# A change to a kernel

A Trainium2 kernel in raw Bass. Each change is traced through the code before it is run; then its result is given, and at the end why.

## The inputs

From the reference program:

~~~python
D_MODEL = 1024
BATCH = 1
SEQ = 1024
DEPTH = 1
DEC_BATCH = 8
DEC_SEQ = 1
PAST_LEN = 2048
PAGE_SIZE = 128
HEAD_DIM = 64
ATTN_WIDTH = D_MODEL // 2
N_HEADS = ATTN_WIDTH // HEAD_DIM
N_KV_HEADS = 2
Q_PER_KV = N_HEADS // N_KV_HEADS
KV_WIDTH = N_KV_HEADS * HEAD_DIM
WINDOW = 128
ROPE_THETA = 10000.0
LRU_WIDTH = D_MODEL - ATTN_WIDTH
LRU_HEADS = 8
LRU_BLOCK = LRU_WIDTH // LRU_HEADS
CONV_WIDTH = 4
LRU_C = 8.0
IN_WIDTH = ATTN_WIDTH + 2 * KV_WIDTH + 2 * LRU_WIDTH
SPLITS = [ATTN_WIDTH, ATTN_WIDTH + KV_WIDTH, ATTN_WIDTH + 2 * KV_WIDTH, ATTN_WIDTH + 2 * KV_WIDTH + LRU_WIDTH]
N_GROUPS = 4
EXPERTS_PER_GROUP = 8
TOP_K = 2
D_EXPERT = D_MODEL // 4
EPS = 1e-6
NEG_INF = -1e30
kernel_name = "hymba_rglru_swa_sink_hmoe_step"
~~~

The reference program's inputs, by name, type and shape:

~~~text
x_prompt: float32 [1, 1024, 1024]
x_sample: float32 [8, 1, 1024]
cache_k_win: float32 [1, 8, 128, 2, 64]
cache_v_win: float32 [1, 8, 128, 2, 64]
state_conv: float32 [1, 8, 3, 512]
state_lru_h: float32 [1, 8, 512]
ln1_g: float32 [1, 1024]
w_in: float32 [1, 1024, 1792]
w_conv: float32 [1, 4, 512]
b_conv: float32 [1, 512]
w_rg_a: float32 [1, 8, 64, 64]
b_rg_a: float32 [1, 512]
w_rg_x: float32 [1, 8, 64, 64]
b_rg_x: float32 [1, 512]
lru_lambda: float32 [1, 512]
attn_sinks: float32 [1, 8]
gn_attn: float32 [1, 512]
gn_lru: float32 [1, 512]
w_out: float32 [1, 1024, 1024]
ln2_g: float32 [1, 1024]
w_router_grp: float32 [1, 1024, 4]
b_router_grp: float32 [1, 4]
w_router_exp: float32 [1, 1024, 32]
b_router_exp: float32 [1, 32]
w_exp_gate: float32 [1, 4, 8, 1024, 256]
w_exp_up: float32 [1, 4, 8, 1024, 256]
w_exp_down: float32 [1, 4, 8, 256, 1024]
final_g: float32 [1024]
~~~

## The kernel

This version passes the check below. Parts that the changes do not touch are left out, as marked.

~~~python
from contextlib import ExitStack
import numpy as np
import concourse.bass as bass
from concourse import mybir
F32 = mybir.dt.float32
BF16 = mybir.dt.bfloat16
I32 = mybir.dt.int32
U32 = mybir.dt.uint32
ALU = mybir.AluOpType
ACT = mybir.ActivationFunctionType
AX_X = mybir.AxisListType.X
ds = bass.ds
P = 128
D_MODEL = 1024
KD = D_MODEL // P
SEQ = 1024
NDEC = 8
TOKENS = SEQ + NDEC
NPT = SEQ // P
NT = NPT + 1
HEAD_DIM = 64
N_HEADS = 8
N_KV = 2
WINDOW = 128
# ... lines 25 to 30 stand in the diff
CHUNK = TOKENS // 3
PAST_LEN = 2048
# ... lines 33 to 42 left out
EPS = 1e-6
# ... lines 44 to 48 left out
C_N = 41
O_XS, O_HS, O_XL, O_HL, O_N = 0, 8, 16, 19, 20
K_ID, K_UP, K_MASK, K_CS, K_THR, K_IE, K_IV, K_VALID = 0, 128, 256, 1280, 1856, 1864, 1896, 1912
K_N = 1912 + NT
class Count:
    def __init__(self):
        self.base, self.n = 0, 0
    def up(self):
        self.n += 1
        return 1
    def now(self):
        return self.base + self.n
    def at(self, base):
        self.base, self.n = base, 0
def build(nc, a):
# ... lines 64 to 67 left out
    with ExitStack() as ctx:
        def sb(name, shape, dt=F32):
            return ctx.enter_context(nc.sbuf_tensor(name, shape, dt))
        def sem(name):
            return ctx.enter_context(nc.semaphore(name))
        class Region:
            def __init__(self, name, words):
                self.t, self.words, self.at = sb(name, [P, words]), words, 0
            def cut(self, *shape):
                n = int(np.prod(shape))
                v = self.t[:, self.at:self.at + n]
                self.at += n
                assert self.at <= self.words, (self.at, self.words)
                if len(shape) == 2:
                    v = v.rearrange("p (a b) -> p a b", a=shape[0])
                if len(shape) == 3:
                    v = v.rearrange("p (a b c) -> p a b c", a=shape[0], b=shape[1])
                return v
            def phase(self, at=0):
                self.at = at
        PS = ctx.enter_context(nc.psum_tensor("PS", [P, 8, 512], F32))
        cst = sb("cst", [P, K_N])
        ones = sb("ones", [P, P])
        mhalf = sb("mhalf", [P, 1])
        warm = sb("warm", [P, 1])
        g1 = sb("g1", [P, KD])
        gna = sb("gna", [P, NFT])
        sinkb = sb("sinkb", [P, N_HEADS])
        sinkc = sb("sinkc", [N_HEADS, 1])
        chp = sb("chp", [P, NFT, C_N])
# ... lines 98 to 102 left out
        ssx, varx, rsx, ssa, ssl, val, ral, ss2, var2, rs2 = (stat[:, i, :] for i in range(10))
# ... lines 104 to 106 left out
        xin = sb("xin", [P, 2, D_MODEL])
        rot = sb("rot", [P, 2, ATTN + KV])
        smo = sb("smo", [P, NFT, O_N])
        ident = cst[:, K_ID:K_ID + P]
        upper = cst[:, K_UP:K_UP + P]
        RA = Region("RA", KD * NT * P)
        xT_all = RA.cut(KD, NT * P)
        RA.phase()
        x2_all = RA.cut(NT, D_MODEL)
        RB = Region("RB", KD * NT * P)
        mT_all = RB.cut(KD, NT * P)
        RB.phase(NFT * NT * P)
# ... lines 119 to 124 stand in the diff
        wxy1 = RC.cut(KD, 2 * P)
        RC.phase()
        wout = RC.cut(KD, D_MODEL)
        KQ = KD * QKV // D_MODEL
        RC.phase()
        wexp1 = RC.cut(WXP)
        RE = Region("RE", 9900)
        wxy0 = RE.cut(KD, 2 * P)
        wgate = RE.cut(2, 2 * P)
        v_all = RE.cut(NT + 1, KV)
        kT_all = RE.cut((NT + 1) * P)
        rbc = RE.cut(NT * P)
        kTs = RE.cut(NDEC, P)
        Vs = RE.cut(NDEC, P)
# ... lines 139 to 145 stand in the diff
        wxy = [wxy0, wxy1]
        RB.phase()
        wexp2 = RB.cut(WXP)
# ... lines 149 to 158 stand in the diff
        dsink = RD.cut(N_HEADS)
        es = RD.cut(N_HEADS)
        den = RD.cut(N_HEADS)
        rinv = RD.cut(N_HEADS)
        RD.phase()
        xlb = RD.cut(CONV - 1 + TOKENS)
# ... lines 165 to 177 left out
        saS = xin[:, 0, :]
# ... lines 179 to 220 left out
        junk = sb("junk", [P, D_MODEL], BF16)
# ... lines 222 to 230 left out
        par_in = sem("par_in")
# ... lines 232 to 234 left out
        wqkv_in = [sem("wqkv_in0"), sem("wqkv_in1")]
        mem0 = sem("mem0")
        x_sq = sem("x_sq")
        x_var = sem("x_var")
# ... lines 239 to 245 stand in the diff
        es_ok = sem("es_ok")
        qkv_ps = sem("qkv_ps")
        u_ok = sem("u_ok")
        v_ok = sem("v_ok")
        pt_ps = sem("pt_ps")
        pta_ok = sem("pta_ok")
        ptd_ok = sem("ptd_ok")
# ... lines 253 to 264 stand in the diff
        rbc_ps = sem("rbc_ps")
        rbc_ok = sem("rbc_ok")
# ... lines 267 to 272 left out
        gate_ok = sem("gate_ok")
        s_ok = sem("s_ok")
# ... lines 275 to 281 left out
        sqb_ok = sem("sqb_ok")
# ... lines 283 to 308 left out
        ss2_ok = sem("ss2_ok")
# ... lines 310 to 341 left out
        yoa_ok = sem("yoa_ok")
# ... lines 343 to 346 left out
        ss3_ok = sem("ss3_ok")
# ... lines 348 to 351 left out
        dve_done = sem("dve_done")
# ... lines 353 to 356 left out
        x_in = [sem("x_in0"), sem("x_in1")]
# ... lines 358 to 366 left out
        block = ctx.enter_context(nc.Block())
        def unit(j, i):
# ... lines 369 to 374 stand in the diff
        def _(sp):
            def load_x(t, p, rows, sems):
                sp.dma_start(xin[0:rows, p, :], a["x"][ds(t * P, rows), :]).then_inc(sems[p], 16)
            load_x(0, 0, P, x_in)
            sp.dma_start(cst[:, 0:K_MASK], a["cst"][:, 0:K_MASK]).then_inc(id_in, 16)
            sp.dma_start(g1[:, :], a["g1"]).then_inc(g1_in, 16)
            sp.dma_start(wqkv[:, 0:KD // 2, :], a["wqkv"][:, 0:KD // 2, :]).then_inc(wqkv_in[0], 16)
            sp.dma_start(wqkv[:, KD // 2:, :], a["wqkv"][:, KD // 2:, :]).then_inc(wqkv_in[1], 16)
            sp.dma_start(cst[:, K_MASK:], a["cst"][:, K_MASK:]).then_inc(cst_in, 16)
            sp.dma_start(sinkb[:, :], a["sinks"].partition_broadcast(P)).then_inc(sinks_in, 16)
            load_x(1, 1, P, x_in)
            for dst, name in ((gna[:, :], "gna"), (sinkc[:, :], "sinkc"), (chp[:, :, :], "chp"),
                              (wr[:, :, :], "wr"), (payload[:, :, :], "payload"), (kTs, "kTs"), (Vs, "Vs")):
                sp.dma_start(dst, a[name]).then_inc(par_in, 16)
            sp.dma_start(brb[:, :], a["b_router"].partition_broadcast(P)).then_inc(par_in, 16)
# ... lines 390 to 404 stand in the diff
            for f in range(2):
                load_wxy(f, f)
            sp.wait_ge(rot_ok, NT)
            sp.wait_ge(v_ok, NT)
            sp.dma_start(a["p_k"], rot[:, 1, ATTN:]).then_inc(kwin_out, 16)
            sp.dma_start(a["p_v"], v_all[:, NPT, :]).then_inc(kwin_out, 16)
            sp.dma_start(a["s_k"][:, WINDOW - 1, :], rot[0:NDEC, 0, ATTN:]).then_inc(kwin_out, 16)
            sp.dma_start(a["s_v"][:, WINDOW - 1, :], v_all[0:NDEC, NT, :]).then_inc(kwin_out, 16)
            sp.dma_start(vnew, v_all[0:NDEC, NT, :]).then_inc(vnew_out, 16)
            sp.wait_ge(vnew_out, 16)
            sp.wait_ge(par_in, 16 * 8)
# ... lines 416 to 423 left out
                load_wxy(2 + p, p)
            sp.wait_ge(yg_ps, 3 * NFT)
# ... lines 426 to 432 stand in the diff
            load_x(1, 1, P, x_in2)
            sp.dma_start(gfb, a["gf"].partition_broadcast(P)).then_inc(gf_in, 16)
            sp.wait_ge(sa_pv, NDEC)
# ... lines 436 to 475 left out
            def load_y(t):
                rows = rows_of(t)
                sp.dma_start(yp[0:rows, t % 4, :], ypair[2 * t * P:2 * t * P + 2 * rows, :]
                             .rearrange("(q two) d -> q (two d)", two=2)).then_inc(yp_in[t % 4], 16)
            for t in range(4):
                load_y(t)
            for t in range(NT):
# ... lines 483 to 486 left out
                rows = rows_of(t)
                sp.dma_start(a["y"][t * P:t * P + rows, :], ob[0:rows, t % 2, :]).then_inc(o_out[t % 2], 16)
# ... lines 489 to 491 left out
            sp.wait_ge(kv_dec, 48)
            sp.wait_ge(smo_out, 16)
# ... lines 494 to 505 stand in the diff
            pool.memset(lists[:, :, :], NOROW).then_inc(gm0, 1)
            pool.wait_ge(gm0, 1)
            pool.dma_start(rowlist.rearrange("(p n) c -> p n c", p=CAP), lists[:, :, :]).then_inc(lists_init, 16)
# ... lines 509 to 527 stand in the diff
            def stage_next(t, p):
# ... lines 529 to 535 stand in the diff
            with pool.Fori(0, NFT) as f:
                pool.wait_ge(y2_ok, f + 1)
                alone(pool)
# ... lines 539 to 541 left out
                pool.wait_ge(sqb_ok, f + 2)
                nc.gpsimd.tensor_tensor(sqacc, sqacc, sqb, ALU.add).then_inc(pool_done, 1)
                pool.wait_ge(pool_done, 2 * f + 3)
            pool.memset(junk[:, 0:2], 0.0).then_inc(sqacc_ok, 1)
            pool.wait_ge(lru_ok, NFT + 1)
            for t in range(2):
                stage(t, t, slice(NFT, KD)).then_inc(mts_ok, 1)
            pool.wait_ge(varal_ok, 1)
            nc.gpsimd.tensor_tensor(ral, val, mhalf[:, 0:1].to_broadcast([P, NT]), ALU.pow).then_inc(ral_ok, 1)
# ... lines 551 to 643 left out
            pool.memset(junk[:, 0:2], 0.0).then_inc(g_free, 1)
            with pool.Fori(0, NT) as t:
                pool.wait_ge(var3_ok, t + 1)
                root(rs3[:, ds(t, 1)], ss3[:, ds(t, 1)], rs3_ok)
# ... lines 648 to 709 stand in the diff
            act.wait_ge(expl_ok, 1)
            A(drv[:, :, 0], drv[:, :, 0], ACT.Exp, scale=-1.0).then_inc(drv_ok, 1)
            act.wait_ge(sa_m, 2)
            A(saP[:, 0:NFT * NDEC], saT.rearrange("q a b -> q (a b)"), ACT.Square).then_inc(sa_sq, 1)
            act.wait_ge(rbc_ok, 1)
            with act.Fori(0, NFT) as f:
                act.wait_ge(y_ok, 3 * f + 4)
                act.wait_ge(pool_done, 2 * f + 1)
                A(inn, yb, ACT.Square).then_inc(y2_ok, 1)
                for c in range(3):
# ... lines 720 to 723 left out
                    A(trs[:, cols], PS[:, 6, 0:CHUNK], ACT.Tanh, bias=dv[:, 0:1], scale=0.5).then_inc(gate_ok, 1)
                    act.wait_ge(gt_ps, 6 * f + 2 * c + 2)
                    A(tib[:, cols], PS[:, 7, 0:CHUNK], ACT.Tanh, bias=dv[:, 1:2], scale=0.5).then_inc(gate_ok, 1)
                act.wait_ge(gate_ok, 6 * f + 6 + 1)
# ... lines 728 to 736 left out
            def step3(t, p, rounds):
                act.wait_ge(x2_ok, 2 * t + 2)
                act.wait_ge(ss2_ok, t + 1)
                A(junk[:, :], x2_all[:, ds(t, 1), :].rearrange("q o c -> q (o c)"), ACT.Square,
                  accum_out=ss2[:, ds(t, 1)]).then_inc(ss2_ok, 1)
# ... lines 742 to 795 left out
            with act.Fori(0, NT) as t:
                act.wait_ge(x3_ok, t + 1)
                act.wait_ge(ss3_ok, t + 1)
                A(junk[:, :], x2_all[:, ds(t, 1), :].rearrange("q o c -> q (o c)"), ACT.Square,
                  accum_out=ss3[:, ds(t, 1)]).then_inc(ss3_ok, 1)
        @block.vector
        def _(dve):
            V = nc.vector
            for first_pass in (lru_ok, xl_ok, y_ok, yod_ok):
                dve.sem_inc(first_pass, 1)
            dq = Count()
            def bc(ap, n):
                return ap.rearrange("q (m o) -> q m o", o=1).to_broadcast([P, ap.shape[-1], n])
# ... lines 809 to 895 stand in the diff
            dve.wait_ge(dve_done, dq.now())
            V.tensor_scalar(sa_mx[0:8, :], sa_mx[0:8, :], sinkc[:, :], None, ALU.max).then_inc(sa_s, 1)
            dve.wait_ge(sa_s, 9)
            def bc8(ap):
                return ap.rearrange("q (m o) -> q m o", o=1).to_broadcast([8, NDEC, P])
            V.tensor_tensor(s3, s3, bc8(sa_mx[0:8, :]), ALU.subtract).then_inc(sa_s, 1)
            dve.wait_ge(sa_e, 1)
            V.reduce_sum(sa_sum[0:8, :], s3, AX_X).then_inc(dve_done, dq.up())
# ... lines 904 to 906 left out
            V.reciprocal(sa_sum[0:8, :], sa_sum[0:8, :]).then_inc(dve_done, dq.up())
            dve.wait_ge(dve_done, dq.now())
            V.tensor_tensor(s3, s3, bc8(sa_sum[0:8, :]), ALU.mult).then_inc(sa_n, 1)
            dve.wait_ge(par_in, 16 * 8)
# ... lines 911 to 945 left out
            for lo in range(2):
                half = slice(64 * lo, 64 * lo + 64)
                V.tensor_copy(saT[half], PS[half, 7, 0:64].rearrange("q (b t two) -> q t b two", two=2, b=NDEC)[:, :, :, lo]).then_inc(dve_done, dq.up())
            dve.wait_ge(dve_done, dq.now())
            for lo in range(2):
                half = slice(64 * lo, 64 * lo + 64)
# ... lines 952 to 956 left out
            with dve.Fori(0, NFT) as f:
# ... lines 958 to 1000 left out
                V.tensor_tensor_scan(sqh[:, 0:SEQ], wv[:, 0:SEQ], tib[:, 0:SEQ], 0.0, ALU.mult, ALU.add).then_inc(dve_done, dq.up())
                V.tensor_tensor(sm8[:, 0, :], wv[:, SEQ:], cp[:, C_H0:C_H0 + 8], ALU.mult).then_inc(dve_done, dq.up())
                dve.wait_ge(dve_done, dq.now())
                V.tensor_tensor(sqh[:, SEQ:], sm8[:, 0, :], tib[:, SEQ:], ALU.add).then_inc(dve_done, dq.up())
# ... lines 1005 to 1012 left out
                V.tensor_scalar(mT_all[:, ds(f + NFT, 1), 0:TOKENS].rearrange("q o c -> q (o c)"), yb,
                                cp[:, C_GN:C_GN + 1], None, ALU.mult).then_inc(lru_ok, 1)
                assert dq.n == N2, dq.n
            dq.at(base2 + NFT * N2)
            dve.wait_ge(ss_ps, 1)
# ... lines 1018 to 1023 stand in the diff
            V.memset(cnt, 0.0).then_inc(dve_done, dq.up())
            dve.wait_ge(dve_done, dq.now())
# ... lines 1026 to 1028 left out
            def x2_half(t, p, n, rounds):
                if n == 0:
                    dve.wait_ge(x_in2[p], 16 * rounds)
# ... lines 1032 to 1035 left out
                V.scalar_tensor_tensor(x2t, PS[:, 2 * n, :], ral[:, ds(t, 1)], xin[:, p, cols], ALU.mult, ALU.add).then_inc(dve_done, dq.up())
# ... lines 1037 to 1039 left out
            def norm2(t, p, rounds):
                dve.wait_ge(ss2_ok, t + 2)
# ... lines 1042 to 1229 left out
            def mean(t):
                dve.wait_ge(ss3_ok, t + 2)
                V.tensor_scalar(ss3[:, t:t + 1], ss3[:, t:t + 1], 1.0 / D_MODEL, EPS, ALU.mult, ALU.add).then_inc(var3_ok, 1)
# ... lines 1233 to 1239 left out
                if t + 1 < NT:
                    mean(t + 1)
# ... lines 1242 to 1314 stand in the diff
                    .then_inc(sa_s, 1)
            def decode_values():
                pe.wait_ge(sa_n, 1)
                for b in range(NDEC):
                    MM(PS[:, 6, 8 * b:8 * b + 8], saS[0:8, b * P:(b + 1) * P], ident[0:8, 0:8], start=True, stop=True)\
# ... lines 1320 to 1363 left out
            pe.wait_ge(xl_ok, 3 * NFT + 1)
# ... lines 1365 to 1368 left out
            pe.wait_ge(y_ok, 3 * NFT + 1)
            pe.wait_ge(sqacc_ok, 1)
# ... lines 1371 to 1376 stand in the diff
            o.then_inc(ss_ps, 1)
            def xT2_(t, p):
                pe.wait_ge(xn_ok, t + 1)
                for k in range(KD):
                    o = TR(PS[:, 4 + k // 4, (k % 4) * P:(k % 4 + 1) * P], xn[:, p, k * P:(k + 1) * P], ident)
# ... lines 1382 to 1389 left out
            def ranks(t):
                pe.wait_ge(M_ok, t + 1)
                MM(PS[:, 7, 0:NE], upper, M, start=True, stop=True)
                MM(PS[:, 7, NE:2 * NE], ones[:, :], M, start=True, stop=True).then_inc(rk_ps, 1)
# ... lines 1394 to 1440 left out
            def unit_y(u):
                n, p2, p3, r2, r3 = u
                pe.wait_ge(hTa_ok, n + 1)
                for half in range(2):
                    pe.wait_ge(yod_ok if half else yoa_ok, n + 1)
                    for k in range(KF):
                        at = KD * 512 + k * D_MODEL + half * 512
# ... lines 1448 to 1480 left out
    for kind, ok in enumerate((seen & (k >= P), seen)):
# ... lines 1482 to 1497 left out
def layout(inputs):
    n = {k: np.asarray(v) for k, v in inputs.items()}
    pair = [0, 4, 1, 5, 2, 6, 3, 7]
    cst, pay = constants()
    w_in = n["w_in"][0]
    q = w_in[:, :ATTN].reshape(D_MODEL, N_HEADS, HEAD_DIM)[:, pair].reshape(D_MODEL, ATTN)
    wqkv = np.concatenate([q, w_in[:, ATTN:QKV]], 1)
# ... lines 1505 to 1515 left out
    chp = np.concatenate([
        chan(n["w_conv"][0].T), chan(n["b_conv"][0]), chan(n["b_rg_a"][0]), chan(n["b_rg_x"][0]), chan(n["lru_lambda"][0]),
        chan(n["gn_lru"][0]), chan(n["state_conv"][0].transpose(2, 1, 0).reshape(LRU, 24)), chan(n["state_lru_h"][0].T)], 2)
    gna = n["gn_attn"][0].reshape(N_HEADS, HEAD_DIM)[pair].reshape(NFT, P).T
    wo = n["w_out"][0]
    woa = wo[:ATTN].reshape(N_HEADS, HEAD_DIM, D_MODEL)[pair].reshape(ATTN, D_MODEL)
    wgu = np.concatenate([n["w_exp_gate"][0], n["w_exp_up"][0]], -1).reshape(NE, KD, P, 2 * D_EXPERT)
    wd = n["w_exp_down"][0].reshape(NE, KF, P, D_MODEL)
    wexp = np.concatenate([wgu.transpose(0, 2, 1, 3).reshape(NE, P, -1), wd.transpose(0, 2, 1, 3).reshape(NE, P, -1)], 2)
    ck, cv = n["cache_k_win"][0], n["cache_v_win"][0]
# ... lines 1526 to 1532 stand in the diff
        "g2": n["ln2_g"][0], "gf": n["final_g"], "wqkv": tiles(wqkv), "wxy": wxy, "wgate": wg,
        "wout": tiles(np.concatenate([woa, wo[ATTN:]], 0)), "wexp": wexp,
        "conv_old": n["state_conv"][0], "cache_k": ck.reshape(NDEC, WINDOW, KV), "cache_v": cv.reshape(NDEC, WINDOW, KV),
    }
    return {k: np.ascontiguousarray(v) for k, v in out.items()}
OUTS = {"y": (TOKENS, D_MODEL), "p_k": (WINDOW, KV), "p_v": (WINDOW, KV), "s_k": (NDEC, WINDOW, KV),
        "s_v": (NDEC, WINDOW, KV), "s_c": (NDEC, CONV - 2, LRU), "rec": (P, NFT, O_N)}
def kernel(**inputs):
# ... lines 1541 to 1549 left out
    def rows(lo, hi):
        return rec[:, :, lo:hi].transpose(2, 1, 0).reshape(hi - lo, LRU)
    xs, hs, xlast, hlast = rows(O_XS, O_HS), rows(O_HS, O_XL), rows(O_XL, O_HL), rows(O_HL, O_N)
# ... lines 1553 to 1558 left out
~~~

## The check

Each version is built for the chip and then run in the instruction-level simulator with its race detector on. The run must end, and the outputs must be finite and agree with the reference within bounds. A version can fail by a data race, a semaphore race, a deadlock, NaN or inf, wrong values, a read of memory that it has not written, or a refusal by the build. The simulator fills memory that was never written with NaN and refuses most reads of bytes that still belong to an earlier tile.

## Change 1, to the kernel above

~~~diff
--- before.py
+++ after.py
@@ -25,6 +25,7 @@
 ATTN = N_HEADS * HEAD_DIM
 KV = N_KV * HEAD_DIM
 QKV = ATTN + 2 * KV
+DQ = QKV // 4
 LRU = D_MODEL - ATTN
 NFT = LRU // P
 CONV = 4
@@ -119,6 +120,7 @@
         PT = RB.cut(4, 512)
         t1 = RB.cut(ATTN + KV)
         t2 = RB.cut(ATTN + KV)
+        sqa = RB.cut(2, 4, P)
         WXP = KD * D_EXPERT * 2 + KF * D_MODEL
         RC = Region("RC", KD * D_MODEL)
         wqkv = RC.cut(KD, QKV)
@@ -139,7 +141,8 @@
         Qs = RE.cut(NDEC, N_HEADS)
         cp = RE.cut(C_N)
         dv = RE.cut(4)
-        RE.phase(RE.at - NDEC * (2 * P + N_HEADS) - C_N - 4)
+        asq = RE.cut(SEQ)
+        RE.phase(RE.at - SEQ - NDEC * (2 * P + N_HEADS) - C_N - 4)
         mTs = RE.cut(2, KD, P)
         RE.phase()
         wexp0 = RE.cut(WXP)
@@ -149,10 +152,8 @@
         wexp = [wexp0, wexp1, wexp2]
         RD = Region("RD", 9240)
         E = RD.cut(4, 512)
-        qz = RD.cut(2, N_HEADS, P)
-        xs = RD.cut(2, KD, P)
+        qT = RD.cut(4, P)
         u_sb = RD.cut(ATTN + KV)
-        at_st = RD.cut(ATTN)
         rs = RD.cut(N_HEADS)
         mx = RD.cut(N_HEADS)
         nm = RD.cut(N_HEADS)
@@ -239,7 +240,6 @@
         x_rstd = sem("x_rstd")
         xT_ps = sem("xT_ps")
         xs_ok = sem("xs_ok")
-        xTall_ok = sem("xTall_ok")
         s_ps = sem("s_ps")
         nmax_ok = sem("nmax_ok")
         exp_ok = sem("exp_ok")
@@ -253,12 +253,14 @@
         o_ps = sem("o_ps")
         rot_ok = sem("rot_ok")
         qkT_ps = sem("qkT_ps")
-        qz_ok = sem("qz_ok")
+        qT_ok = sem("qT_ok")
+        en_ok = sem("en_ok")
+        rsin_ok = sem("rsin_ok")
         kT_ok = sem("kT_ok")
         attn_ok = sem("attn_ok")
-        aT_ps = sem("aT_ps")
-        aT_ok = sem("aT_ok")
-        ssa_ok = sem("ssa_ok")
+        sqa_ok = sem("sqa_ok")
+        asq_ok = sem("asq_ok")
+        asum_ok = sem("asum_ok")
         drv_ok = sem("drv_ok")
         expl_ok = sem("expl_ok")
         diag_ok = sem("diag_ok")
@@ -369,6 +371,9 @@
             return 6 * j + i, i % 2, i % 3, 3 * j + i // 2, 2 * j + i // 3
         def further(v):
             return v + NE, 0, 0, v + len(range(0, NE, 2)), v + len(range(0, NE, 3))
+        def trig(t, at):
+            return cst[:, K_CS + 64 * t + at:K_CS + 64 * t + at + 32].rearrange("q (o c) -> q o c", o=1)\
+                .to_broadcast([P, 20, 32])
         def alone(eng):
             eng.sem_inc(passed, 1)
         @block.sync
@@ -390,15 +395,10 @@
             sp.dma_start(a["s_k"][:, 0:WINDOW - 1, :], a["cache_k"][:, 1:WINDOW, :]).then_inc(kv_dec, 16)
             sp.dma_start(a["s_v"][:, 0:WINDOW - 1, :], a["cache_v"][:, 1:WINDOW, :]).then_inc(kv_dec, 16)
             sp.dma_start(a["s_c"], a["conv_old"][:, 1:CONV - 1, :]).then_inc(kv_dec, 16)
-            def reload_x(t, p, rows):
+            for t in range(2, NT):
                 sp.wait_ge(xT_ps, 2 * t - 2)
-                alone(sp)
                 sp.wait_ge(x_sq, t - 1)
-                load_x(t, p, rows, x_in)
-            with sp.Fori(0, 3) as j:
-                reload_x(2 * j + 2, 0, P)
-                reload_x(2 * j + 3, 1, P)
-            reload_x(8, 0, NDEC)
+                load_x(t, t % 2, P if t < NPT else NDEC, x_in)
             def load_wxy(f, p):
                 sp.dma_start(wxy[p], a["wxy"][f]).then_inc(wxy_in[p], 16)
                 sp.dma_start(wgate[:, p, :], a["wgate"][f]).then_inc(wxy_in[p], 16)
@@ -426,7 +426,6 @@
             sp.dma_start(wout[:, KQ:, :], a["wout"][:, KQ:, :]).then_inc(wout_in[1], 16)
             sp.wait_ge(lru_ok, NFT + 1)
             sp.dma_start(a["rec"], smo[:, :, :]).then_inc(smo_out, 16)
-            sp.wait_ge(aT_ps, NPT + 1)
             sp.wait_ge(ss_ps, 1)
             sp.dma_start(g2b, a["g2"].partition_broadcast(P)).then_inc(pre_in, 16)
             load_x(0, 0, P, x_in2)
@@ -494,12 +493,10 @@
             sp.wait_ge(vnew_in, 16)
         @block.gpsimd
         def _(pool):
-            for first_pass in (xTall_ok,):
-                pool.sem_inc(first_pass, 1)
             pool.memset(mhalf[:, :], -0.5).then_inc(mem0, 1)
             pool.memset(ones[:, :], 1.0).then_inc(mem0, 1)
             pool.memset(stat[:, :, :], 1.0).then_inc(mem0, 1)
-            pool.memset(qz, 0.0).then_inc(mem0, 1)
+            pool.memset(Qs, 0.0).then_inc(mem0, 1)
             pool.memset(kT_all[:, 0:P], 0.0).then_inc(mem0, 1)
             pool.memset(v_all[:, 0, :], 0.0).then_inc(mem0, 1)
             pool.memset(mT_all[:, 0:NFT, SEQ:], 0.0).then_inc(mem0, 1)
@@ -509,19 +506,22 @@
             def root(out, var, signal):
                 nc.gpsimd.tensor_tensor(out, var, mhalf[:, 0:1], ALU.pow).then_inc(signal, 1)
             pool.wait_ge(mem0, 7)
-            def tile1(t, p):
-                pool.wait_ge(xs_ok, 2 * t + 2)
-                nc.gpsimd.tensor_copy(xT_all[:, :, ds(t * P, P)], xs[:, p]).then_inc(xTall_ok, 1)
+            def sum_squares(b):
+                pool.wait_ge(sqa_ok, b + 1)
+                h = sqa[:, b % 2]
+                nc.gpsimd.tensor_tensor(h[:, 0:2, :], h[:, 0:2, :], h[:, 2:4, :], ALU.add).then_inc(asum_ok, 1)
+                pool.wait_ge(asum_ok, b + 1)
+                nc.gpsimd.tensor_tensor(asq[:, b * P:(b + 1) * P], h[:, 0, :], h[:, 1, :], ALU.add).then_inc(asq_ok, 1)
+            for t in range(NT):
                 pool.wait_ge(x_var, t + 1)
-                root(rsx[:, ds(t, 1)], varx[:, ds(t, 1)], x_rstd)
-            tile1(0, 0)
-            with pool.Fori(0, 4) as j:
-                tile1(2 * j + 1, 1)
-                tile1(2 * j + 2, 0)
-            pool.wait_ge(aT_ps, NPT + 1)
+                root(rsx[:, t:t + 1], varx[:, t:t + 1], x_rstd)
+                pool.wait_ge(u_ok, t + 1)
+                nc.gpsimd.tensor_tensor(t2.rearrange("q (h c) -> q h c", c=32), u_sb.rearrange("q (h c) -> q h c", c=32),
+                                        trig(t, 32), ALU.mult).then_inc(rsin_ok, 1)
+                if t >= 1:
+                    sum_squares(t - 1)
             pool.wait_ge(qkT_ps, 2 * NT)
             pool.wait_ge(attn_ok, NPT)
-            pool.wait_ge(ssa_ok, NPT + 1)
             pool.wait_ge(rbc_ps, 1)
             def stage(t, p, half=slice(0, KD)):
                 return nc.gpsimd.tensor_copy(mTs[:, p, half], mT_all[:, half, ds(t * P, P)])
@@ -529,7 +529,6 @@
                 pool.wait_ge(op_ps, 2 * t - 2)
                 stage(t, p).then_inc(mts_ok, 1)
             pool.memset(sqacc, 0.0).then_inc(pool_done, 1)
-            pool.wait_ge(aT_ok, NPT + 1)
             pool.wait_ge(sa_m, 2)
             for t in range(2):
                 stage(t, t, slice(0, NFT)).then_inc(mta_ok, 1)
@@ -648,62 +647,57 @@
         @block.scalar
         def _(act):
             A = nc.scalar.activation
-            for first_pass in (ssa_ok, aT_ok, gate_ok, s_ok, sqb_ok, ss2_ok, ss3_ok, yoa_ok):
+            for first_pass in (gate_ok, s_ok, sqb_ok, ss2_ok, ss3_ok, yoa_ok):
                 act.sem_inc(first_pass, 1)
-            def step1(t, p, rounds, att):
-                b = t - 1
-                if att:
-                    act.wait_ge(xTall_ok, t)
-                for k in range(KD):
-                    if k % 4 == 0:
-                        act.wait_ge(xT_ps, 2 * t + 1 + k // 4)
-                    o = A(xs[:, p, k, :], PS[:, 2 + k // 4, (k % 4) * P:(k % 4 + 1) * P], ACT.Copy, scale=g1[:, k:k + 1])
-                    if k % 4 == 3:
-                        o.then_inc(xs_ok, 1)
-                act.wait_ge(x_in[p], 16 * rounds)
-                if att:
-                    act.wait_ge(x_sq, t)
-                    act.wait_ge(ssa_ok, b + 1)
-                A(junk[:, :], xin[:, p, :], ACT.Square, accum_out=ssx[:, ds(t, 1)]).then_inc(x_sq, 1)
-                if att:
-                    act.wait_ge(nmax_ok, b + 1)
-                    for h in range(N_HEADS):
-                        e = E[:, h // 2, (h % 2) * 256:(h % 2 + 1) * 256]
-                        A(e, e, ACT.Exp, bias=nm[:, h:h + 1], accum_out=rs[:, h:h + 1]).then_inc(exp_ok, 1)
-                    A(es, dsink, ACT.Exp).then_inc(es_ok, 1)
-                    act.wait_ge(pt_ps, 4 * b + 2)
-                    A(PT[:, 0, :], PS[:, 0, :], ACT.Copy).then_inc(pta_ok, 1)
+            def evict_x(t, half):
+                act.wait_ge(xT_ps, 2 * t + 1 + half)
+                for k in range(4 * half, 4 * half + 4):
+                    o = A(xT_all[:, k, t * P:(t + 1) * P], PS[:, 7 if half else 4, (k % 4) * P:(k % 4 + 1) * P], ACT.Copy,
+                          scale=g1[:, k:k + 1])
+                o.then_inc(xs_ok, 1)
+            def softmax(b):
+                act.wait_ge(nmax_ok, b + 1)
+                A(es, dsink, ACT.Exp).then_inc(es_ok, 1)
+                for h in range(N_HEADS):
+                    e = E[:, h // 2, (h % 2) * 256:(h % 2 + 1) * 256]
+                    A(e, e, ACT.Exp, bias=nm[:, h:h + 1], accum_out=rs[:, h:h + 1]).then_inc(exp_ok, 1)
+            def evict_qkv(t):
                 act.wait_ge(qkv_ps, t + 1)
                 act.wait_ge(x_rstd, t + 1)
-                if att:
+                if t >= 1:
                     act.wait_ge(rot_ok, t)
-                A(u_sb[:, 0:ATTN], PS[:, 4, :], ACT.Copy, scale=rsx[:, ds(t, 1)])
-                A(u_sb[:, ATTN:], PS[:, 5, 0:KV], ACT.Copy, scale=rsx[:, ds(t, 1)]).then_inc(u_ok, 1)
-                A(v_all[:, ds(t + 1, 1), :], PS[:, 5, KV:2 * KV].rearrange("q (o c) -> q o c", o=1), ACT.Copy,
-                  scale=rsx[:, ds(t, 1)]).then_inc(v_ok, 1)
-                if att:
-                    act.wait_ge(pt_ps, 4 * b + 4)
-                    A(PT[:, 2, :], PS[:, 2, :], ACT.Copy).then_inc(pta_ok, 1)
-                act.wait_ge(qkT_ps, 2 * t + 1)
-                for lo in range(2):
-                    half = slice(64 * lo, 64 * lo + 64)
-                    o = A(qz[half, p, lo::2, :], PS[half, 7, :].rearrange("q (h c) -> q h c", h=4), ACT.Copy)
-                o.then_inc(qz_ok, 1)
-                if att:
-                    act.wait_ge(attn_ok, b + 1)
-                    act.wait_ge(x_sq, t + 1)
-                    A(junk[:, 0:ATTN], at_st, ACT.Square, accum_out=ssa[:, ds(b, 1)]).then_inc(ssa_ok, 1)
-                    act.wait_ge(aT_ps, b + 2)
-                    for k in range(NFT):
-                        o = A(mT_all[:, k, ds(b * P, P)], PS[:, 6, k * P:(k + 1) * P], ACT.Copy, scale=gna[:, k:k + 1])
-                    o.then_inc(aT_ok, 1)
+                if t < NPT:
+                    A(u_sb[:, 0:ATTN], PS[:, 4, :], ACT.Copy, scale=rsx[:, t:t + 1])
+                    A(u_sb[:, ATTN:], PS[:, 5, 0:KV], ACT.Copy, scale=rsx[:, t:t + 1]).then_inc(u_ok, 1)
+                    A(v_all[:, t + 1, :], PS[:, 5, KV:2 * KV], ACT.Copy, scale=rsx[:, t:t + 1]).then_inc(v_ok, 1)
+                    return
+                r8 = rsx[0:NDEC, t:t + 1]
+                for j in range(3):
+                    A(u_sb[0:NDEC, j * DQ:(j + 1) * DQ], PS[32 * j:32 * j + NDEC, 4, 0:DQ], ACT.Copy, scale=r8)
+                A(u_sb[0:NDEC, 3 * DQ:], PS[96:96 + NDEC, 4, 0:ATTN + KV - 3 * DQ], ACT.Copy, scale=r8).then_inc(u_ok, 1)
+                A(v_all[0:NDEC, t + 1, :], PS[96:96 + NDEC, 4, ATTN + KV - 3 * DQ:DQ], ACT.Copy, scale=r8).then_inc(v_ok, 1)
             act.wait_ge(g1_in, 16)
             act.wait_ge(mem0, 7)
-            step1(0, 0, 1, False)
+            for t in range(NT):
+                b = t - 1
+                evict_x(t, 0)
+                evict_x(t, 1)
+                act.wait_ge(x_in[t % 2], 16 * (t // 2 + 1))
+                A(junk[:, :], xin[:, t % 2, :], ACT.Square, accum_out=ssx[:, t:t + 1]).then_inc(x_sq, 1)
+                if b >= 0:
+                    softmax(b)
+                evict_qkv(t)
+                if b >= 0:
+                    for q in (0, 2):
+                        act.wait_ge(pt_ps, 2 * b + 1 + q // 2)
+                        A(PT[:, q, :], PS[:, q, :], ACT.Copy).then_inc(pta_ok, 1)
+                    act.wait_ge(o_ps, b + 1)
+                    if b >= 2:
+                        act.wait_ge(asq_ok, b - 1)
+                    A(sqa[:, b % 2].rearrange("q a c -> q (a c)"), PS[:, 6, :], ACT.Square).then_inc(sqa_ok, 1)
+                act.wait_ge(qkT_ps, 2 * t + 1)
+                A(qT.rearrange("q a c -> q (a c)"), PS[:, 7, :], ACT.Copy, scale=HEAD_DIM ** -0.5).then_inc(qT_ok, 1)
             act.wait_ge(par_in, 16 * 8)
-            with act.Fori(0, 4) as j:
-                step1(2 * j + 1, 1, j + 1, True)
-                step1(2 * j + 2, 0, j + 2, True)
             act.wait_ge(sa_s, 1 + 8 + 1)
             A(saS[0:8, :], saS[0:8, :], ACT.Exp)
             A(sa_es[0:8, :], sa_mx[0:8, :], ACT.Exp, bias=sinkc[:, :], scale=-1.0).then_inc(sa_e, 1)
@@ -809,87 +803,89 @@
             dve.wait_ge(cst_in, 16)
             dve.wait_ge(sinks_in, 16)
             dve.wait_ge(mem0, 7)
-            def step1(t, p, att, mask):
+            def variance(t):
+                dve.wait_ge(x_sq, t + 1)
+                V.tensor_scalar(varx[:, t:t + 1], ssx[:, t:t + 1], 1.0 / D_MODEL, EPS, ALU.mult, ALU.add).then_inc(x_var, 1)
+            def maxima(b):
+                kind = K_MASK + (512 if b else 0)
+                mask = cst[:, kind:kind + 256]
+                for n, q in enumerate((0, 2, 1, 3)):
+                    if n % 2 == 0:
+                        dve.wait_ge(s_ps, 2 * b + 1 + n // 2)
+                    for i in range(2):
+                        h = 2 * q + i
+                        V.tensor_tensor_reduce(E[:, q, 256 * i:256 * i + 256], PS[:, q, 256 * i:256 * i + 256], mask, 1.0,
+                                               sinkb[:, h:h + 1], ALU.add, ALU.max, mx[:, h:h + 1]).then_inc(dve_done, dq.up())
+                dve.wait_ge(dve_done, dq.now())
+                V.tensor_tensor(dsink, sinkb[:, :], mx, ALU.subtract)
+                V.tensor_scalar(nm, mx, -1.0, None, ALU.mult).then_inc(nmax_ok, 1)
+            def normalise(b, lo):
+                hs = slice(4 * lo, 4 * lo + 4)
+                if lo == 0:
+                    dve.wait_ge(es_ok, b + 1)
+                dve.wait_ge(exp_ok, 8 * b + 4 * lo + 4)
+                V.tensor_tensor(den[:, hs], rs[:, hs], es[:, hs], ALU.add).then_inc(dve_done, dq.up())
+                dve.wait_ge(dve_done, dq.now())
+                V.reciprocal(rinv[:, hs], den[:, hs]).then_inc(dve_done, dq.up())
+                dve.wait_ge(dve_done, dq.now())
+                for h in range(4 * lo, 4 * lo + 4):
+                    e = E[:, h // 2, (h % 2) * 256:(h % 2 + 1) * 256]
+                    V.tensor_scalar(e, e, rinv[:, h:h + 1], None, ALU.mult).then_inc(en_ok, 1)
+            def evict_pt(b, q):
+                dve.wait_ge(pt_ps, 2 * b + 1 + q // 2)
+                V.tensor_copy(PT[:, q, :], PS[:, q, :]).then_inc(ptd_ok, 1)
+            for t in range(NT):
                 b = t - 1
-                dve.wait_ge(x_sq, t + 1)
-                V.tensor_scalar(varx[:, ds(t, 1)], ssx[:, ds(t, 1)], 1.0 / D_MODEL, EPS, ALU.mult, ALU.add)\
-                    .then_inc(x_var, 1)
-                if att:
-                    for q in range(4):
-                        dve.wait_ge(s_ps, 4 * b + q + 1)
-                        if q == 0:
-                            dve.wait_ge(pt_ps, 4 * b + 1)
-                        V.scalar_tensor_tensor(E[:, q, :], PS[:, q, :], HEAD_DIM ** -0.5, mask, ALU.mult, ALU.add).then_inc(dve_done, dq.up())
-                        dve.wait_ge(dve_done, dq.now())
-                        V.reduce_max(mx[:, 2 * q:2 * q + 2], E[:, q, :].rearrange("q (a c) -> q a c", a=2), AX_X).then_inc(dve_done, dq.up())
-                    dve.wait_ge(dve_done, dq.now())
-                    V.tensor_tensor(mx, mx, sinkb[:, :], ALU.max).then_inc(dve_done, dq.up())
-                    dve.wait_ge(dve_done, dq.now())
-                    V.tensor_tensor(dsink, sinkb[:, :], mx, ALU.subtract)
-                    V.tensor_scalar(nm, mx, -1.0, None, ALU.mult).then_inc(nmax_ok, 1)
-                    for q in (1, 3):
-                        dve.wait_ge(pt_ps, 4 * b + q + 2)
-                        V.tensor_copy(PT[:, q, :], PS[:, q, :]).then_inc(ptd_ok, 1)
-                    dve.wait_ge(es_ok, b + 1)
-                    dve.wait_ge(exp_ok, 8 * b + 8)
-                    V.tensor_tensor(den, rs, es, ALU.add).then_inc(dve_done, dq.up())
-                    dve.wait_ge(dve_done, dq.now())
-                    V.reciprocal(rinv, den).then_inc(dve_done, dq.up())
+                variance(t)
+                if b >= 0:
+                    maxima(b)
+                    normalise(b, 0)
+                    normalise(b, 1)
+                    evict_pt(b, 1)
                 dve.wait_ge(u_ok, t + 1)
-                cos = cst[:, ds(t * 64 + K_CS, 32)].rearrange("q (o c) -> q o c", o=1).to_broadcast([P, 20, 32])
-                sin = cst[:, ds(t * 64 + (K_CS + 32), 32)].rearrange("q (o c) -> q o c", o=1).to_broadcast([P, 20, 32])
                 uv = u_sb.rearrange("q (h c) -> q h c", c=32)
-                V.tensor_tensor(t1.rearrange("q (h c) -> q h c", c=32), uv, cos, ALU.mult).then_inc(dve_done, dq.up())
-                V.tensor_tensor(t2.rearrange("q (h c) -> q h c", c=32), uv, sin, ALU.mult).then_inc(dve_done, dq.up())
-                dve.wait_ge(dve_done, dq.now())
+                V.tensor_tensor(t1.rearrange("q (h c) -> q h c", c=32), uv, trig(t, 0), ALU.mult).then_inc(dve_done, dq.up())
+                if b >= 0:
+                    evict_pt(b, 3)
+                dve.wait_ge(dve_done, dq.now())
+                dve.wait_ge(rsin_ok, t + 1)
                 a4 = t1.rearrange("q (h two c) -> q h two c", two=2, c=32)
                 b4 = t2.rearrange("q (h two c) -> q h two c", two=2, c=32)
-                r4 = rot[:, p, :].rearrange("q (h two c) -> q h two c", two=2, c=32)
+                r4 = rot[:, t % 2, :].rearrange("q (h two c) -> q h two c", two=2, c=32)
                 V.tensor_tensor(r4[:, :, 0, :], a4[:, :, 0, :], b4[:, :, 1, :], ALU.subtract)
                 V.tensor_tensor(r4[:, :, 1, :], a4[:, :, 1, :], b4[:, :, 0, :], ALU.add).then_inc(rot_ok, 1)
-                if att:
+                if b == 0:
+                    dve.wait_ge(par_in, 16 * 8)
+                if b >= 0:
                     dve.wait_ge(o_ps, b + 1)
-                    dve.wait_ge(aT_ps, b + 1)
-                    dve.wait_ge(ssa_ok, b + 1)
-                    V.tensor_tensor(at_st.rearrange("q (h c) -> q h c", c=64), PS[:, 6, :].rearrange("q (h c) -> q h c", c=64),
-                                    bc(rinv, 64), ALU.mult).then_inc(attn_ok, 1)
+                    V.tensor_tensor(mT_all[:, 0:NFT, b * P:(b + 1) * P], PS[:, 6, :].rearrange("q (a c) -> q a c", a=NFT),
+                                    bc(gna[:, :], P), ALU.mult).then_inc(attn_ok, 1)
                 dve.wait_ge(qkT_ps, 2 * t + 2)
-                V.tensor_copy(kT_all[:, ds(t * P + P, P)], PS[:, 5, 2 * P:3 * P]).then_inc(kT_ok, 1)
-            step1(0, 0, False, None)
-            N1 = 13
-            d0 = dq.n
-            with dve.Fori(0, 4) as j:
-                dq.at(j * 2 * N1 + d0)
-                step1(2 * j + 1, 1, True, cst[:, ds((j + 3) // 4 * 512 + K_MASK, 512)])
-                assert dq.n == N1, dq.n
-                dq.at(j * 2 * N1 + d0 + N1)
-                step1(2 * j + 2, 0, True, cst[:, K_MASK + 512:K_MASK + 1024])
-                assert dq.n == N1, dq.n
-            dq.at(d0 + 8 * N1)
-            dve.wait_ge(pt_ps, 4 * NPT + 1)
+                V.tensor_copy(kT_all[:, (t + 1) * P:(t + 2) * P], PS[:, 5, 2 * P:3 * P]).then_inc(kT_ok, 1)
+            dve.wait_ge(o_ps, NPT)
             dve.wait_ge(x_rstd, NT)
             dg = E.rearrange("q a c -> q (a c)")
             for t in range(NT):
                 o = V.tensor_scalar(dg[:, t * P:(t + 1) * P], ident, rsx[:, t:t + 1], None, ALU.mult)
             o.then_inc(diag_ok, 1)
-            dve.wait_ge(qz_ok, NT)
+            dve.wait_ge(qT_ok, NT)
             dve.wait_ge(kT_ok, NT)
-            V.tensor_copy(Qs, qz[:, 0, :, 0:NDEC].rearrange("q h b -> q b h"))
+            for lo in range(2):
+                half = slice(64 * lo, 64 * lo + 64)
+                V.tensor_copy(Qs[half, :, lo::2], qT[half, :, 0:NDEC].rearrange("q k b -> q b k"))
             V.tensor_copy(kTs[:, :, 0], kT_all[:, P + SEQ:P + SEQ + NDEC]).then_inc(sa_q, 1)
             dve.wait_ge(rbc_ps, 1)
             V.tensor_copy(rbc[:, 0:1024].rearrange("q (a c) -> q a c", a=2), PS[:, 0:2, :])
             V.tensor_copy(rbc[:, 1024:1024 + P], PS[:, 2, 0:P]).then_inc(rbc_ok, 1)
             dve.wait_ge(rbc_ok, 1)
-            dve.wait_ge(aT_ps, NPT + 1)
-            dve.wait_ge(ssa_ok, NPT + 1)
+            dve.wait_ge(asq_ok, NPT)
             dve.wait_ge(qkT_ps, 2 * NT)
             V.memset(xlb[:, 0:CONV - 1], 0.0).then_inc(dve_done, dq.up())
             dve.wait_ge(dve_done, dq.now())
             V.memset(mT_all[:, NFT:KD, TOKENS:], 0.0).then_inc(dve_done, dq.up())
             dve.wait_ge(dve_done, dq.now())
             dve.wait_ge(sa_s, 8)
-            V.tensor_scalar(saS[0:8, :].rearrange("q (a c) -> q a c", a=2), PS[0:8, 6:8, :], HEAD_DIM ** -0.5, None,
-                                    ALU.mult).then_inc(dve_done, dq.up())
+            V.tensor_copy(saS[0:8, :].rearrange("q (a c) -> q a c", a=2), PS[0:8, 6:8, :]).then_inc(dve_done, dq.up())
             dve.wait_ge(dve_done, dq.now())
             s3 = saS[0:8, :].rearrange("q (b c) -> q b c", b=NDEC)
             V.reduce_max(sa_mx[0:8, :], s3, AX_X).then_inc(dve_done, dq.up())
@@ -1018,6 +1014,7 @@
             V.tensor_copy(ssl[:, 0:NPT], PS[:, 4, 0:NPT]).then_inc(dve_done, dq.up())
             V.tensor_copy(ssl[0:8, NPT:NT], PS[0:8, 4, NPT:NT]).then_inc(dve_done, dq.up())
             V.tensor_copy(ssa[0:8, NPT:NT], PS[0:8, 4, 16:17]).then_inc(dve_done, dq.up())
+            V.tensor_copy(ssa[:, 0:NPT], PS[:, 4, 24:24 + NPT]).then_inc(dve_done, dq.up())
             dve.wait_ge(dve_done, dq.now())
             V.tensor_scalar(val, ssa, 1.0 / ATTN, EPS, ALU.mult, ALU.add)
             V.tensor_scalar(val2[:, 0, :], ssl, 1.0 / LRU, EPS, ALU.mult, ALU.add).then_inc(varal_ok, 1)
@@ -1242,73 +1239,91 @@
         @block.tensor
         def _(pe):
             MM, TR = nc.tensor.matmul, nc.tensor.transpose
-            for first_pass in (pt_ps, aT_ps):
-                pe.sem_inc(first_pass, 1)
-            def step1(t, p, rounds, att):
-                b = t - 1
-                pe.wait_ge(x_in[p], 16 * rounds)
+            def turn_x(t, half):
+                for k in range(4 * half, 4 * half + 4):
+                    o = TR(PS[:, 7 if half else 4, (k % 4) * P:(k % 4 + 1) * P], xin[:, t % 2, k * P:(k + 1) * P], ident)
+                o.then_inc(xT_ps, 1)
+            def scores(b):
+                pe.wait_ge(qT_ok, b + 1)
+                pe.wait_ge(kT_ok, b + 1)
+                for k in range(4):
+                    for lo in range(2):
+                        half = slice(64 * lo, 64 * lo + 64)
+                        o = MM(PS[:, 2 * lo + k // 2, 256 * (k % 2):256 * (k % 2) + 256], qT[half, k, :],
+                               kT_all[half, b * P:(b + 2) * P], start=True, stop=True)
+                    if k % 2:
+                        o.then_inc(s_ps, 1)
+            def qkv(t):
+                if t >= 1:
+                    pe.wait_ge(v_ok, t)
                 for k in range(KD):
-                    o = TR(PS[:, 2 + k // 4, (k % 4) * P:(k % 4 + 1) * P], xin[:, p, k * P:(k + 1) * P], ident)
-                    if k % 4 == 3:
-                        o.then_inc(xT_ps, 1)
-                if att:
-                    pe.wait_ge(qz_ok, t)
-                    pe.wait_ge(kT_ok, t)
-                    for q in range(4):
-                        if q >= 2:
-                            pe.wait_ge(xs_ok, 2 * t + q - 1)
-                        for h in range(2):
-                            o = MM(PS[:, q, 256 * h:256 * h + 256], qz[:, 1 - p, 2 * q + h, :], kT_all[:, ds(b * P, 2 * P)],
-                                   start=True, stop=True)
-                        o.then_inc(s_ps, 1)
-                pe.wait_ge(xs_ok, 2 * t + 2)
-                for k in range(KD):
-                    if k % (KD // 2) == 0 and not att:
-                        pe.wait_ge(wqkv_in[k // (KD // 2)], 16)
-                    MM(PS[:, 4, :], xs[:, p, k, :], wqkv[:, k, 0:ATTN], start=(k == 0), stop=(k == KD - 1))
-                    o = MM(PS[:, 5, 0:2 * KV], xs[:, p, k, :], wqkv[:, k, ATTN:QKV], start=(k == 0), stop=(k == KD - 1))
+                    if k % 4 == 0:
+                        pe.wait_ge(xs_ok, 2 * t + 1 + k // 4)
+                        if t == 0:
+                            pe.wait_ge(wqkv_in[k // 4], 16)
+                    if t < NPT:
+                        xk = xT_all[:, k, t * P:(t + 1) * P]
+                        MM(PS[:, 4, :], xk, wqkv[:, k, 0:ATTN], start=(k == 0), stop=(k == KD - 1))
+                        o = MM(PS[:, 5, 0:2 * KV], xk, wqkv[:, k, ATTN:QKV], start=(k == 0), stop=(k == KD - 1))
+                    else:
+                        for j in range(4):
+                            o = MM(PS[32 * j:32 * j + NDEC, 4, 0:DQ], xT_all[:, k, SEQ:TOKENS], wqkv[:, k, j * DQ:(j + 1) * DQ],
+                                   start=(k == 0), stop=(k == KD - 1))
                 o.then_inc(qkv_ps, 1)
-                if att:
-                    for q in range(4):
-                        pe.wait_ge(exp_ok, 8 * b + 2 * q + 2)
-                        for c in range(4):
-                            o = TR(PS[:, q, c * P:(c + 1) * P], E[:, q, c * P:(c + 1) * P], ident)
-                        o.then_inc(pt_ps, 1)
-                    pe.wait_ge(aT_ok, b + 1)
-                    pe.wait_ge(v_ok, t)
-                    for q in range(4):
-                        pe.wait_ge(ptd_ok if q % 2 else pta_ok, 2 * b + q // 2 + 1)
-                        for h in range(2):
-                            for kk in range(2):
-                                o = MM(PS[:, 6, q * P + 64 * h:q * P + 64 * h + 64], PT[:, q, (2 * h + kk) * P:(2 * h + kk + 1) * P],
-                                       v_all[:, ds(b + kk, 1), 64 * h:64 * h + 64].rearrange("q o c -> q (o c)"),
-                                       start=(kk == 0), stop=(kk == 1))
-                    o.then_inc(o_ps, 1)
+            def turn_e(b):
+                for lo in range(2):
+                    for k in range(4):
+                        h = 4 * lo + k
+                        pe.wait_ge(en_ok, 8 * b + h + 1)
+                        for kk in range(2):
+                            at = (h % 2) * 256 + kk * P
+                            o = TR(PS[:, 2 * lo + kk, k * P:(k + 1) * P], E[:, h // 2, at:at + P], ident)
+                    o.then_inc(pt_ps, 1)
+            def values(b):
+                pe.wait_ge(pta_ok, 2 * b + 2)
+                pe.wait_ge(ptd_ok, 2 * b + 2)
+                if b >= 1:
+                    pe.wait_ge(attn_ok, b)
+                    pe.wait_ge(sqa_ok, b)
+                pe.wait_ge(v_ok, b + 1)
+                for kk in range(2):
+                    for lo in range(2):
+                        o = MM(PS[64 * lo:64 * lo + 64, 6, :], v_all[:, b + kk, 64 * lo:64 * lo + 64], PT[:, 2 * lo + kk, :],
+                               start=(kk == 0), stop=(kk == 1))
+                o.then_inc(o_ps, 1)
+            def turn_qk(t):
                 pe.wait_ge(rot_ok, t + 1)
                 pe.wait_ge(v_ok, t + 1)
                 for k in range(4):
-                    o = TR(PS[:, 7, k * P:(k + 1) * P], rot[:, p, k * P:(k + 1) * P], ident)
+                    o = TR(PS[:, 7, k * P:(k + 1) * P], rot[:, t % 2, k * P:(k + 1) * P], ident)
                 o.then_inc(qkT_ps, 1)
-                TR(PS[:, 5, 2 * P:3 * P], rot[:, p, ATTN:], ident).then_inc(qkT_ps, 1)
-                if att:
-                    pe.wait_ge(attn_ok, b + 1)
-                    for k in range(4):
-                        o = TR(PS[:, 6, k * P:(k + 1) * P], at_st[:, k * P:(k + 1) * P], ident)
-                    o.then_inc(aT_ps, 1)
+                TR(PS[:, 5, 2 * P:3 * P], rot[:, t % 2, ATTN:], ident).then_inc(qkT_ps, 1)
             pe.wait_ge(id_in, 16)
             pe.wait_ge(mem0, 7)
-            step1(0, 0, 1, False)
-            with pe.Fori(0, 4) as j:
-                step1(2 * j + 1, 1, j + 1, True)
-                step1(2 * j + 2, 0, j + 2, True)
+            pe.wait_ge(x_in[0], 16)
+            turn_x(0, 0)
+            for t in range(NT):
+                if t >= 1:
+                    scores(t - 1)
+                turn_x(t, 1)
+                qkv(t)
+                if t >= 1:
+                    turn_e(t - 1)
+                    values(t - 1)
+                turn_qk(t)
+                if t + 1 < NT:
+                    pe.wait_ge(u_ok, t + 1)
+                    pe.wait_ge(x_in[(t + 1) % 2], 16 * ((t + 1) // 2 + 1))
+                    turn_x(t + 1, 0)
             pe.wait_ge(diag_ok, 1)
             dg = E.rearrange("q a c -> q (a c)")
             MM(PS[:, 0, :], ones[:, :], dg[:, 0:512], start=True, stop=True)
             MM(PS[:, 1, :], ones[:, :], dg[:, 512:1024], start=True, stop=True)
             MM(PS[:, 2, 0:P], ones[:, :], dg[:, 1024:1024 + P], start=True, stop=True).then_inc(rbc_ps, 1)
             pe.wait_ge(rbc_ok, 1)
-            pe.wait_ge(aT_ok, NPT + 1)
-            pe.wait_ge(xTall_ok, NT + 1)
+            pe.wait_ge(attn_ok, NPT)
+            pe.wait_ge(sqa_ok, NPT)
+            pe.wait_ge(qT_ok, NT)
             pe.wait_ge(sa_q, 1)
             for b in range(NDEC):
                 MM(PS[0:8, 6 + b // 4, (b % 4) * P:(b % 4 + 1) * P], Qs[:, b, :], kTs[:, b, :], start=True, stop=True)\
@@ -1371,6 +1386,9 @@
             for t in range(NT):
                 rows = P if t < NPT else NDEC
                 MM(PS[0:rows, 4, t:t + 1], sqacc[:, t * P:t * P + rows], ones[:, 0:1], start=True, stop=True)
+            pe.wait_ge(asq_ok, NPT)
+            for t in range(NPT):
+                MM(PS[:, 4, 24 + t:25 + t], asq[:, t * P:(t + 1) * P], ones[:, 0:1], start=True, stop=True)
             pe.wait_ge(sa_sq, 1)
             for k in range(NFT):
                 o = MM(PS[0:NDEC, 4, 16:17], saP[:, 8 * k:8 * k + 8], ones[:, 0:1], start=(k == 0), stop=(k == NFT - 1))
@@ -1526,7 +1544,7 @@
     out = {
         "x": np.concatenate([n["x_prompt"][0], n["x_sample"][:, 0]], 0),
         "cst": cst, "payload": pay, "g1": n["ln1_g"][0].reshape(KD, P).T, "gna": gna,
-        "sinkc": n["attn_sinks"][0][pair][:, None], "sinks": n["attn_sinks"][0][pair], "chp": chp,
+        "sinkc": n["attn_sinks"][0][pair][:, None], "sinks": n["attn_sinks"][0], "chp": chp,
         "wr": tiles(np.concatenate([n["w_router_grp"][0], n["w_router_exp"][0]], 1)),
         "kTs": ck.reshape(NDEC, WINDOW, KV).transpose(2, 0, 1), "Vs": cv.reshape(NDEC, WINDOW, KV).transpose(1, 0, 2),
         "b_router": np.concatenate([n["b_router_grp"][0], n["b_router_exp"][0]]),
~~~

### Trace

1. The diff, hunk by hunk.
   - Constants and cuts: `DQ` = 768/4 = 192; `sqa` added in RB, `asq` in RE; RD drops `qz`, `xs`, `at_st` and gains `qT`.
   - Semaphores: `xTall_ok`, `qz_ok`, `aT_*`, `ssa_ok` go; `qT_ok`, `en_ok`, `rsin_ok`, `sqa_ok`, `asq_ok`, `asum_ok` come.
   - SP: x reloads unrolled; one `aT_ps` wait removed.
   - Pool: takes the sine product into `t2` and the square sums; memsets `Qs`.
   - ACT: evicts x from banks 4 and 7 into `xT_all`, runs exp, PT q=0,2, squares of bank 6, and `qT`.
   - DVE: fused mask and maximum, normalisation of E, PT q=1,3, product with `gna`, `Qs`.
   - PE: half-array scores, output already transposed, column-tiled decode projection, and `asq` sums in bank 4 columns 24 to 31.
   - Host: `sinks` is no longer permuted.

2. Space. RB: 4608 + 2048 + 640 + 640 + 1024 = 8960 of 9216 words. RE: 2048+512+1280+1280+1152+1024+1024+64+41+4 = 8429, plus 1024 = 9453 of 9900. The new phase is 9453-1024-2112-45 = 6272, the start of `kTs`, as before. `mTs` ends at 8320, below `asq` at 8429. RC holds `wqkv` (6144) and `wxy1` (2048) side by side, so the early `load_wxy(1, 1)` cannot hit `wqkv`.

3. x loads. For t=2 SP waits `xT_ps` 2, given by `turn_x(0, 0)` and `turn_x(0, 1)`, and `x_sq` 1. For t=5 the values are 8 and 4, for t=8 they are 14 and 7: the last readers of the slot. Slot 0 receives loads 0, 2, 4, 6, 8, and the last wait is 80 = 5*16. Rows above 8 at t=8 hold tile 6, so they are written memory.

4. Banks 4, 7 and 5. `turn_x(t+1, 0)` overwrites bank 4 after `u_ok` t+1. `qkv` overwrites the transpose there after `xs_ok` 2t+1. Bank 7 gets `turn_x(t, 1)` after `scores(t-1)` has waited `qT_ok` t; `turn_qk` follows the `xs_ok` 2t+2 wait inside `qkv`. Bank 5 gets the key transpose after `v_ok` t+1, and the next projection after `kT_ok`. All close, also by bank.

5. Scores. Head slot (lo, k) lands in bank 2*lo+k//2, half k%2, so h = 4*lo+k. The column pairing [0,4,1,5,...] puts original head k+4*lo at tile k, half lo. Unpermuted `sinks` is therefore right, and `sinkc` stays permuted because `Qs[half, :, lo::2]` keeps slot 2k+lo. The two row tiles write different banks, 0/1 against 2/3, as the Trainium skill's PSUM page requires for row tiles. After k=1 `s_ps` is 2b+1 with banks 0 and 2 complete; DVE reads q=0,2 first, then q=1,3 after 2b+2.

6. Scale and mask. `qT` carries the factor 1/8, and both the prompt scores and the decode copy drop theirs. The mask kind is 0 at b=0 and 512 later, as in the old loop. The 512-wide rows must be two equal 256-wide masks; that construction is left out, though the old code applied it to two heads at once. The maximum starts from the sink, replacing the separate `ALU.max`.

7. Softmax waits, b=0. `nmax_ok` 1, then `es_ok` 1 and `exp_ok` 1 to 8; DVE waits `exp_ok` 4 and 8. The den and reciprocal steps have `dve_done` waits between. `en_ok` runs 1 to 8 and `turn_e` waits h+1. At b=7 the last values are 64 on both. Overwriting `E` in `maxima(b)` follows `s_ps` 2b+1, which PE reaches after `turn_e(b-1)`. `rs` and `nm` are protected by `nmax_ok` and `exp_ok`.

8. PT. `turn_e` writes bank 2*lo+kk, and `pt_ps` 2b+1 covers banks 0 and 1. ACT takes bank 0, DVE bank 1; then 2 and 3. `values` waits both evict counts at 2b+2, so the next scores cannot meet a reader. Deadlock? ACT reaches the PT wait after `evict_qkv`, whose `qkv_ps` PE gives before `turn_e`; DVE's `evict_pt(b, 1)` precedes its `u_ok` wait and needs nothing from that wait. No cycle.

9. Values. Partition 64*lo+d, block k is head k+4*lo, exactly the layout of `mT_all`. Each lo owns two quadrants of bank 6, so its `start` flag clears only its own bits. `gna` broadcasts over tokens, and DVE has waited `par_in` 128 at b=0, matching eight DMAs.

10. Bank 6 readers. ACT squares `PS[:, 6, :]` after `o_ps` b+1, and DVE multiplies `PS[:, 6, :]` after the same value. Are they ordered? Nothing orders them; both finish before the next write through `attn_ok` and `sqa_ok`. The bytes are only read, so no datum can change. The Trainium skill's PSUM page, however, counts ScalarE-read with VectorE-read of one bank and quadrant as a collision on silicon. Whether the simulator's detector counts two reads is not shown. This stays open as the main risk.

11. Pool. `t2` is rewritten after `u_ok` t+1, which follows `rot_ok` t, so DVE's old reads are over; DVE waits `rsin_ok`. Does Pool read `cst` before its load? `x_var` comes from DVE after its `cst_in` wait, which orders it. `sqa` slots: ACT at b=2 waits `asq_ok` 1, the sum of b=0. The in-place add waits `asum_ok` before its reader. `mem0` still counts seven memsets.

12. Decode projection, t=8. Four 8-row outputs start at partitions 0, 32, 64, 96, one quadrant each, so interleaved groups do not clear one another. Columns: 3*192 = 576, then 64 more reach 640, then 64 to 192 are the 128 value columns. `v_all[8:, 9, :]` is now unwritten, but `values(7)` reads indices 7 and 8, and the printed DMAs of index 9 read rows 0 to 7. Rows of `u_sb` above 8 hold tile 7, finite. The input starts in another quadrant than the scale pointer on ScalarE; the Trainium skill does not say that this is refused.

13. After the loop. `dg` overwrites `E` after `o_ps` 8. `Qs` has zero other halves from the memset, and DVE's write precedes `sa_q`. The memset of `mT_all[:, NFT:KD, TOKENS:]`, which lies over RB scratch, follows `asq_ok` 8. PE waits `attn_ok` 8, `sqa_ok` 8 and `qT_ok` 9 before banks 6 and 7. `base2` is set in a left-out line, so its dependence on `dq` cannot be checked.

14. Norm sums. `asq` column t against ones gives 128 token sums in columns 24 to 31, single-shot groups. The four-step `saP` group starts afterwards and runs uninterrupted, before `ss_ps`. DVE copies them into `ssa[:, 0:NPT]` and waits before `val`.

15. Weighing. Values, counts and ordinary hazards all close in the printed lines. The riskiest new access is the pair of reads of bank 6; as data it is closed by `pe.wait_ge(attn_ok, b)` with `pe.wait_ge(sqa_ok, b)`, but a detector that counts two readers of one bank would report a bank conflict at b=0 or soon after. Since no byte is written during either read, the forecast is a narrow pass.

Verdict before the run: it passes the check (chance of passing: 60 in 100).

### Result

The version failed with a data race.

~~~text
PsumBankConflict: PSUM bank conflict (core 0): Activation READ(PS) and the earlier DVE READ(PS) both use PSUM bank 6, partitions 0-31, and nothing orders them: the earlier instruction is DVE instruction #42 and engine Activation is only synchronized with DVE instructions through #39.
Prior Instruction I-1992 : DVE TensorTensor wait:S[o_ps]>=1 out=[dt.float32@RB_set:[[9216, 128], [1152, 4], [1, 128]]] in=[dt.float32@PS_set+3072:[[4096, 128], [1, 512]], dt.float32@gna_set:[[4, 128], [1, 4], [0, 128]]] op=AluOpType.mult  update:S[attn_ok]++1
Current Instruction I-1298 : ACT Activation wait:S[o_ps]>=1 out=[dt.float32@RB_set+7936:[[9216, 128], [1, 512]]] in=[dt.float32@PS_set+3072:[[4096, 128], [1, 512]], 0, 1, 0] func=ActivationFunctionType.Square  update:S[sqa_ok]++1
  Fi
~~~

## Trying a fix

Step 10 found it: DVE instruction #42, the `gna` product, and Activation's `Square` both wait only `S[o_ps]>=1` and read bank 6, partitions 0-31. The repair must order the reads. `sqa_ok` b+1 before the product does so and keeps ACT independent of DVE's `par_in` wait.

~~~diff
--- before.py
+++ after.py
@@ -859,4 +859,5 @@
                 if b >= 0:
                     dve.wait_ge(o_ps, b + 1)
+                    dve.wait_ge(sqa_ok, b + 1)
                     V.tensor_tensor(mT_all[:, 0:NFT, b * P:(b + 1) * P], PS[:, 6, :].rearrange("q (a c) -> q a c", a=NFT),
                                     bc(gna[:, :], P), ALU.mult).then_inc(attn_ok, 1)
~~~

`sqa_ok` reaches b+1 when the square has finished, so DVE reads bank 6 after ACT in every block. ACT's square needs `o_ps` b+1 and `asq_ok` b-1, neither of which depends on this product, so no cycle arises. Pool's sums follow the same count. Counts and space stay as they were. The risk is a hidden second fault, chiefly the decode rows read across quadrants on ScalarE, or a left-out line after the loop. Chance of passing: 77 in 100.

The patched version passed the check.

The run confirms that `sqa_ok` at b + 1 orders the two reads for the check; the patched version was not run on a chip. The patch cures the fault; the product of a block now always comes after its square. The kept `o_ps` wait is now implied. "keeps ACT independent of DVE's `par_in` wait" holds for the square of block 0 at t=1, but not throughout: at t=2 ACT needs `turn_x(2, 1)`, behind `kT_ok` 2, which DVE gives after `par_in`.

## Why change 1 failed

The deciding rule is in the message and on the Trainium skill's PSUM page: two engines on one bank and quadrant must be ordered, reads included. A common wait on PE's increment releases both readers and orders neither.

Before the change DVE alone read the product's input from bank 6. ACT squared `at_st` in SBUF, and its own read of the bank waited for `aT_ps`, which PE gave after `attn_ok`.

On a chip, overlapping reads would raise `PSUM_COLLISION`, with mostly wrong data in the colliding readers, as that page measured for ScalarE-read with VectorE-read. On a chip. This kernel was not run there.

The trace in hindsight. Step 10 wrote "Nothing orders them", then assumed "The bytes are only read, so no datum can change". The page it cited says the opposite of that assumption: colliding readers mostly get wrong data. Step 15 repeated the error with "Since no byte is written during either read". The finding should have been followed to a forecast of failure.

Step 9 on layout, `start` flags and `par_in`, and step 11 on `t2`, hold. The sums of step 2 recount correctly: 8960 words in RB, 9453 in RE. Step 12 leaves the ScalarE quadrant question open; the patched version keeps those lines and passed the check, which says nothing of the chip. The trace named no second fault, and the patched version's run showed none.

To carry over. When a change makes a second engine read a PSUM bank in the same quadrant, look for a semaphore wait, or a chain of waits through other engines, that puts one reader after the other; a shared wait on the PE producer orders neither, and on trn2 two such reads collide when they overlap.
